# A change to a kernel

A Trainium2 kernel in Tile for eight cores. Each change is traced through the code before it is run; then its result is given, and at the end why.

## The inputs

From the reference program:

~~~python
D_MODEL = 2048
BATCH = 1
SEQ = 256
DEPTH = 2
ALPHA = (2.0 * DEPTH) ** 0.25
BETA = (8.0 * DEPTH) ** -0.25
LN_EPS = 1e-5
HEAD_DIM = 64
N_HEADS = D_MODEL // HEAD_DIM
N_KV = N_HEADS // 8
GROUP = N_HEADS // N_KV
WINDOW = 128
BLOCK = 128
QKV_DIM = (N_HEADS + 2 * N_KV) * HEAD_DIM
POOL_WINDOWS = (2, 4, 8, 16)
N_POOL_GROUPS = len(POOL_WINDOWS)
POOL_GC = D_MODEL // N_POOL_GROUPS
N_KEYS = 128
N_EXPERTS = N_KEYS * N_KEYS
PEER_HEADS = 8
PEER_TOPK = 16
PEER_DK = 128
PEER_CHUNK = 128
N_ATTN_LAYERS = (DEPTH + 1) // 2
N_POOL_LAYERS = DEPTH // 2
kernel_name = "hybrid_swa_pool_peer_deepnorm"
_drawn_inputs = setup_float32
def setup_float32(seed: int = 0) -> dict:
    key = jax.random.key(0)
    ks = jax.random.split(key, 14)
    f32 = jnp.float32
    x = jax.random.normal(ks[0], (BATCH, SEQ, D_MODEL), f32)
    w_qkv = jax.random.normal(ks[1], (N_ATTN_LAYERS, D_MODEL, QKV_DIM), f32) * D_MODEL ** -0.5
    col_scale = jnp.concatenate([jnp.ones(((N_HEADS + N_KV) * HEAD_DIM,), f32),
                                 jnp.full((N_KV * HEAD_DIM,), BETA, f32)])
    w_qkv = w_qkv * col_scale
    w_o = jax.random.normal(ks[2], (N_ATTN_LAYERS, N_HEADS * HEAD_DIM, D_MODEL), f32) * (
        (N_HEADS * HEAD_DIM) ** -0.5 * BETA)
    sinks = jax.random.normal(ks[3], (N_ATTN_LAYERS, N_HEADS), f32) * 0.5
    pool_w = jax.random.normal(ks[4], (N_POOL_LAYERS, N_POOL_GROUPS, POOL_GC, POOL_GC), f32) * (
        POOL_GC ** -0.5 * BETA)
    pool_scale = 1.0 + 0.02 * jax.random.normal(ks[5], (N_POOL_LAYERS, D_MODEL), f32)
    ln_gain = 1.0 + 0.02 * jax.random.normal(ks[6], (DEPTH, 2, D_MODEL), f32)
    ln_bias = 0.02 * jax.random.normal(ks[7], (DEPTH, 2, D_MODEL), f32)
    peer_w_query = jax.random.normal(ks[8], (DEPTH, D_MODEL, PEER_HEADS * 2 * PEER_DK), f32) * D_MODEL ** -0.5
    peer_sub_keys = jax.random.normal(ks[9], (DEPTH, PEER_HEADS, 2, N_KEYS, PEER_DK), f32) * PEER_DK ** -0.5
    peer_u = jax.random.normal(ks[10], (DEPTH, N_EXPERTS, D_MODEL), f32) * D_MODEL ** -0.5
    peer_v = jax.random.normal(ks[11], (DEPTH, N_EXPERTS, D_MODEL), f32) * (PEER_HEADS ** -0.5 * BETA)
    return {"x": x, "attn_w_qkv": w_qkv, "attn_w_o": w_o, "attn_sinks": sinks,
            "pool_w": pool_w, "pool_scale": pool_scale, "ln_gain": ln_gain, "ln_bias": ln_bias,
            "peer_w_query": peer_w_query, "peer_sub_keys": peer_sub_keys,
            "peer_u": peer_u, "peer_v": peer_v}
def setup_float32(seed=0):
    import zlib
    import numpy as np
    out = dict(_drawn_inputs(seed))
    spreads = {}
    factors = {'attn_sinks': 6.853, 'pool_scale': 18.957}
    for name, (base, spread) in spreads.items():
        noise = np.random.default_rng([zlib.crc32(name.encode()), seed]).standard_normal(out[name].shape)
        drawn = base * np.exp(spread * noise) if base else spread * noise
        out[name] = __import__('jax').numpy.asarray(drawn.astype(out[name].dtype))
    for name, factor in factors.items():
        out[name] = (out[name] * factor).astype(out[name].dtype)
    return out
def setup_inputs():
    return {k: jnp.asarray(v).astype(jnp.bfloat16) for k, v in setup_float32(0).items()}
~~~

## The kernel

This version passes the check below. Parts that the changes do not touch are left out, as marked.

~~~python
import numpy as np
import concourse.bass as bass
from concourse import mybir
from concourse.masks import make_identity
from concourse.kernels.custom_comms.mesh import (
    tile_mesh_allgather_device,
    tile_mesh_alltoall_device,
    tile_mesh_reducescatter_device,
)
BF = mybir.dt.bfloat16
F32 = mybir.dt.float32
U32 = mybir.dt.uint32
AF = mybir.ActivationFunctionType
OP = mybir.AluOpType
AX = mybir.AxisListType
CORES = ("core_a", "core_b", "hbm")
RG = [list(range(8))]
ALPHA = float((2.0 * 2) ** 0.25)
EPS = 1e-5
NEG = -3.0e38
def input_shard_spec():
    return {
        "attn_w_o": (None, CORES, None),
        "peer_w_query": (None, None, CORES),
        "peer_sub_keys": (None, CORES, None, None, None),
        "peer_u": (None, CORES, None),
        "peer_v": (None, CORES, None),
    }
def _slope_table():
    slopes = np.array([2.0 ** (-8.0 * (h + 1) / 32) for h in range(32)], np.float32)
    return np.stack([-slopes[4 * c:4 * c + 4].reshape(2, 2).T.reshape(4) for c in range(8)])
# ... lines 32 to 46 left out
def kernel(tc, ins, outs):
# ... lines 48 to 67 left out
    def bounded(v, lo, hi):
        return nc.s_assert_within(v, lo, hi, skip_runtime_bounds_check_because="partition_id is in range(8)")
# ... lines 70 to 75 left out
    ):
        def bank(pool, shape, dt=F32, tag="b"):
            return pool.tile(shape, dt, name="ps", tag=tag)
        loads = []
        DEPTH = [12288]
        def dep(d, ins):
            tc.add_manual_dep(d.ins, ins.name,
                              mybir.DependencyInfo(mybir.DependencyClass.Sync, mybir.DependencyReason.DATA),
                              reason="keep the DMA queues short for the exchanges")
        def ld(out, in_, small=False, size=4096, after=()):
            d = nc.sync.dma_start(out=out, in_=in_)
            for a in after:
                dep(d, a.ins)
            if small:
                return d
            total = (loads[-1][1] if loads else 0) + size
            old = [x for x, t in loads if t <= total - DEPTH[0]]
            if old:
                dep(d, old[-1])
            loads.append((d.ins, total))
            return d
        ident = per.tile([128, 128], BF, name="ident")
        make_identity(nc, ident[:])
        iotaT = per.tile([128, 128, 4], BF, name="iotaT")
        iotaR = per.tile([128, 128], BF, name="iotaR")
        mhalf = per.tile([128, 1], F32, name="mhalf")
        nc.vector.memset(mhalf[:], -0.5)
        res = [per.tile([128, 256], F32, name=f"res{h}") for h in range(2)]
        gb = {}
        blk = per.tile([128, 128], F32, name="blk")
        bt = per.tile([128, 3, 128], BF, name="bt")
        rc = per.tile([128, 2], F32, name="rc")
        pick = per.tile([128, 240], BF, name="pick")
        pair = per.tile([128, 2, 128], BF, name="pair")
        psc = per.tile([128, 512], BF, name="psc")
        pw = per.tile([128, 2, 512], BF, name="pw")
        UT = [[per.tile([128, 8, 512, 2], BF, name=f"ut{l}_{j}", tag=f"ut{j}") for j in range(4)]
              for l in range(2)]
        raws = {}
        def load_u(l, ch, between=(), halves=None, after=()):
            if halves:
                hv = [t[:].rearrange("q (e f) -> q e f", f=512) for t in halves]
            else:
# ... lines 119 to 121 left out
                else:
                    raw = per.tile([128, 8, 512], BF, name="raw", tag="raw", bufs=2)[:]
# ... lines 124 to 139 left out
        def flip_u(l, ch, parts=(0, 2)):
            dst = UT[l][ch // 2][:].bitcast(F32).rearrange("q c e o -> q c (e o)")
            n = 4 if parts == (0, 2) else 2
            for qt in parts:
                o = 256 * (ch % 2) + 64 * qt
                e = 2 * (qt % 2)
                rf = raws[l, ch][qt // 2].bitcast(F32)
                nc.vector.transpose(
                    dst[:, :, o:o + 32 * n].rearrange("q c (e j) -> q e c j", j=32),
                    rf[:, e:e + n, :].rearrange("q e (c i) -> q e c i", i=32),
                )
        def fq(l, ch, *parts):
            return lambda: flip_u(l, ch, parts or (0, 2))
        def load_wq(l):
            wq = per.tile([128, 8, 2, 256], BF, name="wq", tag="wq")
            src = ins["peer_w_query"][l].rearrange("(b c i p) n -> b i c p n", b=4, c=8, i=32, p=2)
            for b in range(4):
                for h in range(2):
                    ld(out=wq[32 * b:32 * b + 32, 4 * h:4 * h + 4], in_=src[b][:, 4 * h:4 * h + 4], size=2048)
            kn = per.tile([128, 2, 128], BF, name="kn", tag="kn")
            ld(out=kn[:], in_=ins["peer_sub_keys"][l, 0].rearrange("p n k -> n p k"))
            return wq, kn
        def flip_keys(kn):
            pt = bank(pm, [128, 2, 128], BF)
            for p in range(2):
                nc.tensor.transpose(pt[:, p, :], kn[:, p, :], ident[:])
            kT = per.tile([128, 2, 128], BF, name="keysT", tag="keysT")
            nc.vector.tensor_copy(kT[:], pt[:])
            return kT
        def load_gb(i, j):
            g = per.tile([128, 256], BF, name=f"g{i}{j}", tag=f"g{j}")
            b = per.tile([128, 256], BF, name=f"b{i}{j}", tag=f"b{j}")
            for dst, nm in ((g, "ln_gain"), (b, "ln_bias")):
                ld(
                    out=dst[:],
                    in_=ins[nm][i, j].rearrange("(dc f) -> dc f", f=256).unsqueeze(1).broadcast_to([8, 16, 256]),
                    small=True,
                )
            gb[i, j] = (g, b)
        def ln_steps(red_, half, i, j, fin, want_f32=True, on_pool=False):
            box = {}
            def fill(fills):
                for f in fills:
                    f()
            def s1():
                red = red_() if callable(red_) else red_
                z = box["z"] = per.tile([128, 256], F32, name="z", tag="z")
                st = box["st"] = per.tile([128, 6], F32, name="st", tag="st", bufs=2)
                sq = box["sq"] = per.tile([128, 256], F32, name="sq", tag="sq")
                if on_pool:
                    nc.gpsimd.tensor_scalar(out=z[:], in0=res[half][:], scalar1=ALPHA, scalar2=None, op0=OP.mult)
                    nc.gpsimd.tensor_tensor(out=z[:], in0=z[:], in1=red[:], op=OP.add)
                    nc.scalar.activation(sq[:], z[:], AF.Identity, accum_out=st[:, 0:1])
                    nc.scalar.activation(sq[:], z[:], AF.Square, accum_out=st[:, 1:2])
                    return
                nc.vector.scalar_tensor_tensor(out=z[:], in0=res[half][:], scalar=ALPHA, in1=red[:], op0=OP.mult,
                                               op1=OP.add, accum_out=st[:, 0:1])
                nc.vector.scalar_tensor_tensor(out=sq[:], in0=z[:], scalar=1.0, in1=z[:], op0=OP.mult,
                                               op1=OP.mult, accum_out=st[:, 1:2])
            def mm():
                st = box["st"]
                ps = box["ps"] = bank(pm, [128, 2])
                nc.tensor.matmul(ps[:, 0:1], blk[:], st[:, 0:1], start=True, stop=True)
                nc.tensor.matmul(ps[:, 1:2], blk[:], st[:, 1:2], start=True, stop=True)
            def s2(*fills):
                if "ps" not in box:
                    mm()
                z, st, sq, ps = box["z"], box["st"], box["sq"], box["ps"]
                g, b = gb[i, j]
                fill(fills[:1])
                nc.vector.tensor_scalar(out=st[:, 2:3], in0=ps[:, 0:1], scalar1=-1.0, scalar2=None, op0=OP.mult)
                nc.vector.tensor_scalar(out=st[:, 5:6], in0=st[:, 2:3], scalar1=ps[:, 0:1], scalar2=EPS, op0=OP.mult, op1=OP.add)
                nc.vector.tensor_tensor(out=st[:, 3:4], in0=ps[:, 1:2], in1=st[:, 5:6], op=OP.add)
                nc.gpsimd.tensor_tensor(out=st[:, 4:5], in0=st[:, 3:4], in1=mhalf[:], op=OP.pow)
                if on_pool:
                    xb = per.tile([128, 256], BF, name="xb", tag="xb", bufs=2)
                    nc.gpsimd.tensor_scalar(out=sq[:], in0=z[:], scalar1=st[:, 2:3], scalar2=st[:, 4:5], op0=OP.add,
                                            op1=OP.mult)
                    nc.gpsimd.tensor_tensor(out=sq[:], in0=sq[:], in1=g[:], op=OP.mult)
                    nc.gpsimd.tensor_tensor(out=xb[:], in0=sq[:], in1=b[:], op=OP.add)
                    fin(xb)
                    nc.gpsimd.tensor_tensor(out=res[half][:], in0=sq[:], in1=b[:], op=OP.add)
                    return
                nc.vector.scalar_tensor_tensor(out=sq[:], in0=z[:], scalar=st[:, 2:3], in1=g[:], op0=OP.add,
                                               op1=OP.mult)
                xb = per.tile([128, 256], BF, name="xb", tag="xb", bufs=2)
                nc.vector.scalar_tensor_tensor(out=xb[:], in0=sq[:], scalar=st[:, 4:5], in1=b[:], op0=OP.mult,
                                               op1=OP.add)
                fin(xb)
                if want_f32:
                    nc.gpsimd.tensor_scalar(out=res[half][:], in0=sq[:], scalar1=st[:, 4:5], scalar2=None, op0=OP.mult)
                    nc.gpsimd.tensor_tensor(out=res[half][:], in0=res[half][:], in1=b[:], op=OP.add)
                fill(fills[1:])
            return s1, s2, mm
        class Sends:
            def __init__(self, stream=None, **outs):
                self.outs = outs
                self.left = list(outs)
                self.cm = tc.collective(replica_groups=RG, shared_outs=[o[1] for o in outs.values()],
                                        sems=len(outs), stream=stream)
                self.cc = self.cm.__enter__()
                self.sems = dict(zip(outs, self.cc.sems))
            def send(self, name, in_, **kw):
                tile, ap = self.outs[name]
                inc = self.cc.remote_dma_broadcast_einops(ap, in_, remote_sem=self.sems[name], **kw)
                self.cc.wait_inc(self.sems[name], inc, acquire=[ap])
                self.left.remove(name)
                if not self.left:
                    self.cm.__exit__(None, None, None)
                return tile
        def xT_tile():
            xT = per.tile([128, 8, 4, 2, 16, 2], BF, name="xT", tag="x4", bufs=3)
            return xT, xT[:].rearrange("q r k d t p -> q r (k d t p)")
        def xc_tile(h):
            xc = xg[h] = per.tile([128, 256], BF, name=f"xg{h}")
            return xc, xc[:]
        def xn_tile():
            xn = per.tile([128, 8, 256], BF, name="xn", tag="x4", bufs=3)
            return xn, xn[:]
        def parts_tile():
            parts = per.tile([128, 8, 256], BF, name="parts", tag="x4", bufs=3)
            return parts, parts[:]
        def pr_tile():
            pr = per.tile([128, 3, 16], BF, name="pr", tag="pr", bufs=2)
            return pr, pr[:]
        def G_tile():
            G = per.tile([128, 8, 16, 16], BF, name="G", tag="G")
            return G, G[:].rearrange("q r n t -> q r (n t)")
        def yr_tile(tag="red", bufs=1):
            yr = per.tile([128, 2, 256], BF, name="yr", tag=tag, bufs=bufs)
            return yr, yr[:]
        grp_of = {}
        xg = [None, None]
        def gather_T(xb, key):
            xl = per.tile([128, 4, 2, 16, 2], BF, name="xl", tag="xl", bufs=2)
            nc.vector.transpose(
                xl[:].bitcast(F32).rearrange("q k d t o -> q (k d t o)"),
                xb[:].bitcast(F32),
            )
            return grp_of[key].send(key, xl[:].rearrange("q k d t p -> q (k d t p)"), repeat="R q f -> S q R f")
        def scatter_cols(xb, key):
            return grp_of[key].send(key, xb[:], rearrange="R (S t) f -> S (R t) f", sizes=dict(S=8, t=16))
        def open_sends(stream=None, **outs):
            g = Sends(stream, **outs)
            for k in outs:
                grp_of[k] = g
        def reduce_scatter(big):
            red = per.tile([128, 256], BF, name="red", tag="red")
            tile_mesh_reducescatter_device(tc, red[:], big[:], "R (S t) (dc f) -> S (dc t) f",
                                           sizes=dict(S=8, t=16, dc=8, f=256), replica_groups=RG)
            return red
        def exchange(big, key):
            return grp_of[key].send(key, big[:], rearrange="R (S t) (dc f) -> S (dc t) R f",
                                    sizes=dict(S=8, t=16, dc=8, f=256))
        def add_up(parts, pool):
            ps = bank(pool, [128, 256])
            for r in range(8):
                nc.tensor.matmul(ps[:], ident[:], parts[:, r, :], start=r == 0, stop=r == 7)
            return ps
        evacs = []
        def evac_rows(accs, both=True):
            big = per.tile([128, 2048], BF, name="big", tag="big")
            evacs.clear()
            for n in range(4):
                if both and n % 2 == 0:
                    evacs.append(nc.vector.tensor_copy(big[:, 512 * n:512 * n + 512], accs[n][:]))
                else:
                    evacs.append(nc.scalar.copy(big[:, 512 * n:512 * n + 512], accs[n][:]))
            return big
        def interleave(main, side):
            todo = sorted(side)
            for i, m in enumerate(main):
                while todo and todo[0] * 2 <= i:
                    for f in side[todo.pop(0)]:
                        f()
                m()
            for k in todo:
                for f in side[k]:
                    f()
        xT_of = {}
        ENG = mybir.EngineType
        order = tc.manual_schedule(engines={ENG.PE, ENG.DVE, ENG.Activation, ENG.Pool, ENG.SP})
        order.__enter__()
        with tc.sbuf_pool(name="att", bufs=1) as att:
            xs = [att.tile([128, 2048], BF, name=f"x{h}") for h in range(2)]
            slp = att.tile([128, 4], F32, name="slp")
# ... lines 326 to 328 left out
            wqa = att.tile([128, 16, 256], BF, name="wqa")
            for g in range(2):
                ld(out=wqa[:, 8 * g:8 * g + 8, :], in_=wsrc[:, 8 * g:8 * g + 8, bass.ds(pid * 256, 256)], small=True)
            wka = att.tile([128, 16, 128], BF, name="wka")
            ld(out=wka[:, :, 0:64], in_=wsrc[:, :, bass.ds(bounded(2048 + (pid >> 1) * 64, 2048, 2240), 64)], small=True)
            dist = att.tile([128, 256], F32, name="dist")
# ... lines 335 to 340 left out
            bias = att.tile([128, 2, 4, 256], BF, name="bias")
            bval = att.tile([128, 4, 256], F32, name="bval")
            for s in range(4):
                nc.vector.tensor_scalar(out=bval[:, s, :], in0=dist[:], scalar1=slp[:, s:s + 1], scalar2=None, op0=OP.mult)
            nc.scalar.copy(bias[:, 0], bval[:])
            snk = att.tile([128, 2, 2], BF, name="snk")
            ld(out=snk[:].rearrange("q a b -> q (a b)"),
               in_=ins["attn_sinks"][:, bass.ds(pid * 4, 4)].broadcast_to([128, 4]), small=True)
            wva = att.tile([128, 16, 64], BF, name="wva")
            ld(out=wva[:], in_=wsrc[:, :, bass.ds(bounded(2304 + (pid >> 1) * 64, 2304, 2496), 64)], small=True)
            ld(out=xs[1][:], in_=ins["x"][0, 128:256, :])
            wo = att.tile([128, 2, 2048], BF, name="wo")
# ... lines 353 to 355 left out
            resb = att.tile([128, 2, 256], BF, name="resb")
            def ld_res(h):
                ld(out=resb[:, h, :],
                   in_=ins["x"][0, bass.ds(pid * 16 + 128 * h, 16), :].rearrange("t (dc f) -> dc t f", f=256), small=True)
# ... lines 360 to 365 left out
            warm = att.tile([128, 2], BF, name="warm")
            nc.vector.memset(warm[:], 0.0)
            warmed = att.tile([128, 8, 2], BF, name="warmed")
# ... lines 369 to 373 left out
            wexp = att.tile([128, 1], F32, name="wexp")
            nc.scalar.activation(wexp[:], mhalf[:], AF.Exp)
            parts0 = per.tile([128, 2048], BF, name="parts0", tag="x4", bufs=3)
            open_sends(**{f"p0{n}": (parts0, parts0[:, 512 * n:512 * n + 512]) for n in range(4)}, xT00=xT_tile())
            xT = [att.tile([128, 16, 128], BF, name=f"xTa{h}") for h in range(2)]
            xps = {}
            def flip_x(h, pool):
                xps[h] = []
                for g in range(2):
                    pt = bank(pool, [128, 8, 128], BF)
                    for k in range(8):
                        nc.tensor.transpose(pt[:, k, :], xs[h][:, 128 * (8 * g + k):128 * (8 * g + k) + 128], ident[:])
                    xps[h].append(pt)
            def evac_x(h, eng):
                for g in range(2):
                    dst = xT[h][:, 8 * g:8 * g + 8, :]
                    if eng[g] == "v":
                        nc.vector.tensor_copy(dst, xps[h][g][:])
                    else:
                        nc.scalar.copy(dst, xps[h][g][:])
            snf = att.tile([128, 4], F32, name="snf")
            qT = [att.tile([128, 2, 128], BF, name=f"qT{h}") for h in range(2)]
            kT = att.tile([128, 256], BF, name="kTa")
            vv = att.tile([128, 2, 128], BF, name="vv")
            def att_q(h, halves=(0, 1)):
                if 0 in halves:
                    box["pq", h] = bank(pacc, [128, 2, 128])
                pq = box["pq", h]
                for g in halves:
                    for m in range(2):
                        for k in range(8 * g, 8 * g + 8):
                            nc.tensor.matmul(pq[:, m, :], wqa[:, k, 128 * m:128 * m + 128], xT[h][:, k, :],
                                             start=(m, k) == (0, 0), stop=(m, k) == (1, 15))
                if 1 in halves:
                    nc.scalar.mul(qT[h][:], pq[:], 0.125)
            def att_k(h):
                pk = bank(pacc, [128, 128])
                for k in range(16):
                    nc.tensor.matmul(pk[:], wka[:, k, :], xT[h][:, k, :],
                                     start=k == 0, stop=k == 15)
                nc.vector.tensor_copy(kT[:, 128 * h:128 * h + 128], pk[:])
            def att_v(h):
                pv = bank(pacc, [128, 128])
                for k in range(16):
                    nc.tensor.matmul(pv[:], xT[h][:, k, :], wva[:, k, :].unsqueeze(1).broadcast_to([128, 2, 64]),
                                     start=k == 0, stop=k == 15)
                nc.scalar.copy(vv[:, h, :], pv[:])
            box = {}
            def scores(h):
                W = 128 * (h + 1)
                s0 = 256 - W
                sc = att.tile([128, 4, W], F32, name=f"sc{h}")
                mx = att.tile([128, 6, 4], F32, name=f"mx{h}")
                pss = []
                for par in range(2):
                    ps = bank(pm, [128, 2, W])
                    for hl in range(2):
                        nc.tensor.matmul(ps[:], ident[:], bias[:, hl, 2 * par:2 * par + 2, s0:256], start=hl == 0, stop=False)
                    for hp in range(2):
                        nc.tensor.matmul(ps[:, hp, :], qT[h][64 * par:64 * par + 64, hp, :],
                                         kT[64 * par:64 * par + 64, 0:W], start=False, stop=hp == 1)
                    nc.vector.tensor_reduce(out=mx[:, 0, 2 * par:2 * par + 2], in_=ps[:], axis=AX.X, op=OP.max)
                    pss.append(ps)
                nc.vector.tensor_tensor(out=mx[:, 0, :], in0=mx[:, 0, :], in1=snf[:], op=OP.max)
                nc.vector.tensor_scalar(out=mx[:, 1, :], in0=mx[:, 0, :], scalar1=-1.0, scalar2=None, op0=OP.mult)
                nc.vector.tensor_tensor(out=mx[:, 2, :], in0=snf[:], in1=mx[:, 0, :], op=OP.subtract)
                box[h] = (sc, mx, pss)
            def exps(h):
                sc, mx, pss = box[h]
                for s in range(4):
                    nc.scalar.activation(sc[:, s, :], pss[s // 2][:, s % 2, :], AF.Exp, bias=mx[:, 1, s:s + 1],
                                         accum_out=mx[:, 3, s:s + 1])
                nc.scalar.activation(mx[:, 4, :], mx[:, 2, :], AF.Exp)
            def norm(h):
                W = 128 * (h + 1)
                sc, mx, pss = box[h]
                nc.vector.tensor_tensor(out=mx[:, 3, :], in0=mx[:, 3, :], in1=mx[:, 4, :], op=OP.add)
                nc.vector.reciprocal(mx[:, 5, :], mx[:, 3, :])
                pb = att.tile([128, 4, W], BF, name=f"pb{h}")
                for s in range(4):
                    if h == 0 or s % 2 == 0:
                        nc.vector.tensor_scalar(out=pb[:, s, :], in0=sc[:, s, :], scalar1=mx[:, 5, s:s + 1],
                                                scalar2=None, op0=OP.mult)
                    else:
                        nc.scalar.mul(pb[:, s, :], sc[:, s, :], mx[:, 5, s:s + 1])
                box["pb", h] = pb
            def probs(h):
                pb = box["pb", h]
                pT = box["pT", h] = att.tile([128, h + 1, 4, 128], BF, name=f"pT{h}")
                for blkk in range(h + 1):
                    pt = bank(pm, [128, 4, 128], BF)
                    for s in range(4):
                        nc.tensor.transpose(pt[:, s, :], pb[:, s, 128 * blkk:128 * blkk + 128], ident[:])
                    nc.scalar.copy(pT[:, blkk], pt[:])
            def heads(h):
                pT = box["pT", h]
                oT = box["oT", h] = att.tile([128, 2, 128], BF, name=f"oT{h}")
                po = [bank(pm, [128, 2, 128]) for _ in range(2)]
                for par in range(2):
                    for blkk in range(h + 1):
                        nc.tensor.matmul(po[par][:], vv[:, blkk, :], pT[:, blkk, 2 * par:2 * par + 2], start=blkk == 0, stop=blkk == h)
                nc.scalar.copy(oT[0:64], po[0][0:64])
                nc.vector.tensor_copy(oT[64:128], po[1][64:128])
            reds = {}
            def att_out(h):
                oT = box["oT", h]
                accs = []
                for n in range(4):
                    a = bank(pacc, [128, 512])
                    for hp in range(2):
                        nc.tensor.matmul(a[:], oT[:, hp, :], wo[:, hp, 512 * n:512 * n + 512], start=hp == 0, stop=hp == 1)
                    accs.append(a)
                if h:
                    reds[h] = reduce_scatter(evac_rows(accs, both=False))
                    return
                big = per.tile([128, 2048], BF, name="big", tag="big")
                for n in range(4):
                    nc.scalar.copy(big[:, 512 * n:512 * n + 512], accs[n][:])
                    reds[n, 0] = grp_of[f"p0{n}"].send(f"p0{n}", big[:, 512 * n:512 * n + 512],
                                                       rearrange="R (S t) f -> S (R t) f", sizes=dict(S=8, t=16))
            def fin_T(l, h):
                def f(xb):
                    xT_of[l, h] = gather_T(xb, f"xT{l}{h}")
                return f
            def spin(n):
                ps = bank(ph, [128, 512])
                for _ in range(n):
                    nc.tensor.matmul(ps[:], ident[:], wo[:, 0, 0:512], start=True, stop=True)
            flip_x(0, pm)
            evac_x(0, "va")
            nc.vector.tensor_tensor(out=bias[:, 1], in0=bval[:], in1=bias[:, 0], op=OP.subtract)
            att_q(0)
            nc.vector.tensor_copy(wka[:, :, 64:128], wka[:, :, 0:64])
            att_k(0)
            nc.vector.tensor_copy(snf[:].rearrange("q (par hp) -> q par hp", hp=2), snk[:].rearrange("q hp par -> q par hp"))
            scores(0)
            exps(0)
            norm(0)
            att_v(0)
            flip_x(1, ph)
            evac_x(1, "av")
            probs(0)
            att_q(1, (0,))
            heads(0)
            att_out(0)
            att_q(1, (1,))
            zps = bank(ph, [128, 256])
            def take(blocks):
                for n in blocks:
                    for d in (2 * n, 2 * n + 1):
                        nc.tensor.matmul(zps[:], pick[:, 112 - 16 * d:240 - 16 * d], parts0[:, 256 * d:256 * d + 256],
                                         start=d == 0, stop=d == 7)
                return zps
            lnA = ln_steps(lambda: take((2, 3)), 0, 0, 0, fin_T(0, 0))
            for h in range(2):
                nc.gpsimd.tensor_copy(res[h][:], resb[:, h, :])
            flip_u(0, 0)
            load_u(0, 4)
            att_k(1)
            scores(1)
            exps(1)
            take((0, 1))
            att_v(1)
            lnA[0]()
            norm(1)
            lnA[2]()
            spin(3)
            probs(1)
            lnA[1]()
            spin(3)
            heads(1)
            spin(2)
            att_out(1)
            for qt in range(4):
                flip_u(0, 1, (qt,))
            load_u(0, 5)
            keysT0 = flip_keys(kn0)
            open_sends("route", xT01=xT_tile(), pr00=pr_tile(), G00=G_tile(), pr01=pr_tile())
            lnB = ln_steps(reds[1], 1, 0, 0, fin_T(0, 1))
            flip_u(0, 2)
        with tc.sbuf_pool(name="vp", bufs=1, reuse_waits="tile") as vp:
            V = [[vp.tile([128, 2048], BF, name=f"v0_{n}", tag=f"v{n}") for n in range(16)], []]
            V_ORDER = [list(range(16)), list(range(4, 16)) + list(range(4))]
            def load_v(l, a=0, b=16, after=()):
                for n in V_ORDER[l][a:b]:
                    for e in range(2):
                        ld(out=V[l][n][:, 1024 * e:1024 * e + 1024],
                           in_=ins["peer_v"][l, 128 * n:128 * n + 128, 1024 * e:1024 * e + 1024], after=after)
                        after = ()
            class Route:
                def __init__(self, l, h, wq, keysT):
                    self.l, self.h, self.wq, self.keysT = l, h, wq, keysT
                    self.ohs = {}
                def qs(self):
                    self.q()
                    self.s()
                def q(self):
                    xT = xT_of[self.l, self.h]
                    pq = bank(pm, [128, 2, 128])
                    for p in range(2):
                        for k in range(16):
                            c, par = k // 2, k % 2
                            nc.tensor.matmul(pq[:, p, :], self.wq[:, c, par, 128 * p:128 * p + 128],
                                             xT[:, :, c % 4, c // 4, :, par], start=k == 0, stop=k == 15)
                    qs = self.qT = per.tile([128, 2, 128], BF, name="qs", tag="qs", bufs=2)
                    nc.scalar.copy(qs[:], pq[:])
                def s(self):
                    qs = self.qT
                    ps = self.ps = bank(pm, [128, 2, 128])
                    for p in range(2):
                        nc.tensor.matmul(ps[:, p, :], qs[:, p, :], self.keysT[:, p, :], start=True, stop=True)
                def top1(self, sides=(0, 1)):
                    ps = self.ps
                    if 0 in sides:
                        self.sv = per.tile([128, 2, 16], F32, name="sv", tag="sv", bufs=2)
                        self.si = per.tile([128, 2, 16], U32, name="si", tag="si", bufs=2)
                        self.w = per.tile([128, 2, 128], F32, name="w", tag="w", bufs=1)
                    sv, si, w = self.sv, self.si, self.w
                    for p in sides:
                        nc.vector.max(out=sv[:, p, 0:8], in_=ps[:, p, :])
                        nc.vector.match_replace(out=w[:, p, :], in_to_replace=sv[:, p, 0:8], in_values=ps[:, p, :], imm_value=NEG)
                        nc.vector.max(out=sv[:, p, 8:16], in_=w[:, p, :])
                        nc.vector.max_index(out=si[:, p, 0:8], in_max=sv[:, p, 0:8], in_values=ps[:, p, :])
                        nc.vector.max_index(out=si[:, p, 8:16], in_max=sv[:, p, 8:16], in_values=w[:, p, :])
                def top2(self):
                    sv, si = self.sv, self.si
                    cd = per.tile([128, 256], F32, name="cd", tag="cd", bufs=1)
                    nc.vector.tensor_tensor(
                        out=cd[:].rearrange("q (a b) -> q a b", b=16),
                        in0=sv[:, 0, :].unsqueeze(2).broadcast_to([128, 16, 16]),
                        in1=sv[:, 1, :].unsqueeze(1).broadcast_to([128, 16, 16]), op=OP.add)
                    bst = per.tile([128, 20], F32, name="bst", tag="bst", bufs=2)
                    pos = per.tile([128, 16], U32, name="pos", tag="pos", bufs=2)
                    cd2 = per.tile([128, 256], F32, name="cd2", tag="w", bufs=1)
                    nc.vector.max(out=bst[:, 0:8], in_=cd[:])
                    nc.vector.match_replace(out=cd2[:], in_to_replace=bst[:, 0:8], in_values=cd[:], imm_value=NEG)
                    nc.vector.max(out=bst[:, 8:16], in_=cd2[:])
                    ex = per.tile([128, 16], F32, name="ex", tag="ex", bufs=2)
                    nc.vector.tensor_scalar(out=bst[:, 16:17], in0=bst[:, 0:1], scalar1=-0.5, scalar2=None, op0=OP.mult)
                    th = per.tile([128, 2, 16], F32, name="th", tag="th", bufs=1)
                    nc.scalar.activation(th[:, 0, :], bst[:, 0:16], AF.Tanh, bias=bst[:, 16:17], scale=0.5)
                    nc.vector.max_index(out=pos[:, 0:8], in_max=bst[:, 0:8], in_values=cd[:])
                    nc.vector.max_index(out=pos[:, 8:16], in_max=bst[:, 8:16], in_values=cd2[:])
                    ij = per.tile([128, 2, 16], U32, name="ij", tag="ij", bufs=2)
                    nc.vector.tensor_scalar(out=ij[:, 0, :], in0=pos[:], scalar1=4, scalar2=None, op0=OP.logical_shift_right)
                    nc.vector.tensor_scalar(out=ij[:, 1, :], in0=pos[:], scalar1=15, scalar2=None, op0=OP.bitwise_and)
                    ijb = per.tile([128, 2, 2, 16], BF, name="ijb", tag="ijb", bufs=2)
                    nc.vector.tensor_copy(ijb[:, 0], ij[:])
                    nc.vector.tensor_copy(ijb[:, 1], si[:])
                    eq = per.tile([128, 2, 16, 16], BF, name="eq", tag="eq", bufs=1)
                    nc.vector.tensor_tensor(out=eq[:], in0=iotaR[:, 0:16].unsqueeze(1).unsqueeze(1).broadcast_to([128, 2, 16, 16]),
                                            in1=ijb[:, 0].unsqueeze(3).broadcast_to([128, 2, 16, 16]), op=OP.is_equal)
                    nc.vector.tensor_scalar(out=th[:, 1, :], in0=th[:, 0, :], scalar1=-1.0, scalar2=1.0, op0=OP.mult, op1=OP.add)
                    nc.vector.reciprocal(th[:, 1, :], th[:, 1, :])
                    nc.vector.scalar_tensor_tensor(out=ex[:], in0=th[:, 0, :], scalar=1.0, in1=th[:, 1, :], op0=OP.add,
                                                   op1=OP.mult, accum_out=bst[:, 17:18])
                    nc.vector.reciprocal(bst[:, 18:19], bst[:, 17:18])
                    pk = self.pk = per.tile([128, 48], BF, name="pk", tag="pk", bufs=2)
                    nc.vector.tensor_tensor(out=eq[:], in0=eq[:],
                                            in1=ijb[:, 1].unsqueeze(2).broadcast_to([128, 2, 16, 16]), op=OP.mult)
                    nc.vector.tensor_scalar(out=pk[:, 32:48], in0=ex[:], scalar1=bst[:, 18:19], scalar2=None, op0=OP.mult)
                    with nc.allow_low_precision("one-hot sums of integers up to 127 are exact in bf16"):
                        nc.vector.tensor_reduce(out=pk[:, 0:32].rearrange("q (p k) -> q p k", k=16), in_=eq[:], axis=AX.X, op=OP.add)
                def picks(self):
                    pp = bank(pm, [48, 128], BF)
                    nc.tensor.transpose(pp[:], self.pk[:], ident[:])
                    pks = per.tile([48, 128], BF, name="pks", tag="pks", bufs=2)
                    nc.vector.tensor_copy(pks[:], pp[:])
                    key = f"pr{self.l}{self.h}"
                    self.pr = grp_of[key].send(key, pks[:], rearrange="R (x k) (S t) -> S (R k) x t",
                                               sizes=dict(x=3, k=16, S=8, t=16))
                def g(self, tg, pool):
                    self.oh(tg)
                    self.gm(tg, pool)
                def oh(self, tg):
                    pr = self.pr
                    o1 = per.tile([128, 128, 4], BF, name="o1", tag="o1", bufs=2)
                    o2 = per.tile([128, 128, 4], BF, name="o2", tag="o2", bufs=2)
                    ix = [pr[:, i, 4 * tg:4 * tg + 4].unsqueeze(1).broadcast_to([128, 128, 4]) for i in range(3)]
                    nc.vector.tensor_tensor(out=o2[:], in0=iotaT[:], in1=ix[1], op=OP.is_equal)
                    nc.vector.tensor_tensor(out=o1[:], in0=iotaT[:], in1=ix[0], op=OP.is_equal)
                    nc.vector.tensor_tensor(out=o2[:], in0=o2[:], in1=ix[2], op=OP.mult)
                    self.ohs[tg] = (o1, o2)
                def gm(self, tg, pool):
                    if tg == 0:
                        self.Gs = (per.tile([128, 8, 16, 16], BF, name="Gs", tag="x4", bufs=3) if self.h == 1
                                   else per.tile([128, 8, 16, 16], BF, name="Gs", tag="big"))
                    Gs = self.Gs
                    o1, o2 = self.ohs.pop(tg)
                    pg = bank(pool, [128, 4, 128])
                    for t in range(4):
                        nc.tensor.matmul(pg[:, t, :], o2[:, :, t], o1[:, :, t], start=True, stop=True)
                    dst = Gs[:, :, :, 4 * tg:4 * tg + 4].rearrange("q s n t -> q (s n) t")
                    self.last = nc.scalar.copy(dst, pg[:].rearrange("q t n -> q n t"))
                    if tg == 3:
                        key = f"G{self.l}{self.h}"
                        src = Gs[:].rearrange("q s n t -> q s (n t)")
                        if key in grp_of:
                            self.G = grp_of[key].send(key, src, rearrange="R P S F -> S P R F")
                        else:
                            self.G, dst = G_tile()
                            tile_mesh_alltoall_device(tc, dst, src, replica_groups=RG, stream="route")
            class Experts:
                def __init__(self, l, h, r, groups=(0, 4, 8, 12, 16)):
                    self.l, self.h, self.r, self.groups = l, h, r, groups
                    self.a = None
                def h_piece(self, n, half):
                    xT = xT_of[self.l, self.h]
                    if n == 0 and half == 0:
                        self.a = per.tile([128, 16, 128], BF, name="a", tag="a", bufs=2)
                    g0 = max(g for g in self.groups if g <= n)
                    g1 = min(g for g in self.groups if g > n)
                    if n == g0 and half == 0:
                        self.hp = bank(ph, [128, 4, 128])
                    for k in range(8 * half, 8 * half + 8):
                        c, par = k // 2, k % 2
                        nc.tensor.matmul(self.hp[:, n - g0, :], UT[self.l][n // 4][:, c, 128 * (n % 4):128 * (n % 4) + 128, par],
                                         xT[:, :, c % 4, c // 4, :, par], start=k == 0, stop=k == 15)
                    if n == g1 - 1 and half == 1:
                        nc.scalar.activation(self.a[:, g0:g1, :], self.hp[:, 0:g1 - g0, :], AF.Gelu)
                def apply(self, n4):
                    G = self.r.G
                    av = self.a[:, 4 * n4:4 * n4 + 4, :].rearrange("q n (r t) -> q n r t", t=16)
                    nc.vector.tensor_tensor(out=av, in0=av,
                                            in1=G[:, :, 4 * n4:4 * n4 + 4, :].rearrange("q r n t -> q n r t"), op=OP.mult)
                def v_piece(self, i, half):
                    n = V_ORDER[self.l][i]
                    if i == 0 and half == 0:
                        self.accs = [bank(pacc, [128, 512]) for _ in range(4)]
                    for d in (2 * half, 2 * half + 1):
                        nc.tensor.matmul(self.accs[d][:], self.a[:, n, :], V[self.l][n][:, 512 * d:512 * d + 512],
                                         start=i == 0, stop=i == 15)
                def fin(self, **kw):
                    big = evac_rows(self.accs, **kw)
                    if (self.l, self.h) != (0, 0):
                        return reduce_scatter(big)
                    parts = exchange(big, "parts1")
                    return lambda: add_up(parts, pm)
                def hs(self):
                    return [lambda n=n, h=h: self.h_piece(n, h) for n in range(16) for h in range(2)]
                def vs(self):
                    return [lambda n=n, h=h: self.v_piece(n, h) for n in range(16) for h in range(2)]
            def fin_nat(h):
                def f(xb):
                    scatter_cols(xb, f"xn{h}")
                return f
            pbox = {}
            def pool1(h):
                pmx = bank(ph, [128, 2, 128])
                for k in range(2):
                    nc.tensor.matmul(pmx[:, k, :], xg[h][:, 128 * k:128 * k + 128], bt[:, h, :], start=True, stop=h == 0)
                    if h == 1:
                        nc.tensor.matmul(pmx[:, k, :], xg[0][:, 128 * k:128 * k + 128], bt[:, 2, :], start=False, stop=True)
                mT = pbox[h] = per.tile([128, 2, 128], BF, name="mT", tag="o1", bufs=2)
                nc.scalar.copy(mT[:], pmx[:])
            def pool2(h):
                mT = pbox[h]
                py = bank(pm, [128, 512])
                for k in range(2):
                    nc.tensor.matmul(py[:], mT[:, k, :], pw[:, k, :], start=k == 0, stop=k == 1)
                yb = per.tile([128, 2, 256], BF, name="yb", tag="o2", bufs=2)
                nc.vector.scalar_tensor_tensor(out=yb[:].rearrange("q a b -> q (a b)"), in0=py[:], scalar=rc[:, h:h + 1], in1=psc[:], op0=OP.mult, op1=OP.mult)
                yr = grp_of[f"yr{h}"].send(f"yr{h}", yb[:], rearrange="R (S t) j f -> S (R t) j f", sizes=dict(S=8, t=16))
                def both():
                    ps = bank(pm, [128, 256])
                    for j in range(2):
                        nc.tensor.matmul(ps[:], pair[:, j, :], yr[:, j, :], start=j == 0, stop=j == 1)
                    return ps
                lnp[h] = ln_steps(both, h, 1, 0, fin_T(1, h))
            lnp = {}
            lnv = {}
            lnf = {}
            def put_out(h, xo, parts=1):
                n = 8 // parts
                for p in range(parts):
                    (nc.scalar if p % 2 else nc.sync).dma_start(out=out[0, 128 * h:128 * h + 128, 256 * n * p:256 * n * p + 256 * n],
                                      in_=xo[:, n * p:n * p + n, :].rearrange("q a b -> q (a b)"))
            def store0(xb):
                xo0, dst = xn_tile()
                tile_mesh_allgather_device(tc, dst, xb[:], "R (dc t) f -> S (R t) dc f", sizes=dict(dc=8, t=16),
                                           replica_groups=RG)
                put_out(0, xo0)
# ... lines 756 to 759 left out
            def small_loads():
                load_gb(0, 1)
                ld(out=bt[:], in_=bt_t[bass.ds(pid, 1)].rearrange("o p a t -> (o p) a t"), small=True)
                ld(out=rc[:], in_=rc_t[bass.ds(pid, 1)].rearrange("o p a -> (o p) a"), small=True)
                ld(out=pair[:], in_=pair_t[:, :, :], small=True)
                ld(out=psc[:], in_=ins["pool_scale"][:, bass.ds(grp * 512, 512)].broadcast_to([128, 512]), small=True)
                ld(
                    out=pw[:],
                    in_=ins["pool_w"][0, bass.ds(grp, 1), bass.ds(bounded((pid & 1) * 256, 0, 256), 256), :]
                    .rearrange("o (k p) n -> p (o k) n", p=128))
            def fu(l, ch, nxt=None):
                def f():
                    flip_u(l, ch)
                    if nxt is not None:
                        load_u(l, nxt)
                return f
            hA, hB = eA.hs(), eB.hs()
            nx = {}
            def next_wq():
                nx["wq"], nx["kn"] = load_wq(1)
            def next_keys():
                nx["keysT"] = flip_keys(nx["kn"])
            def ev(out_, e, l, h, j, fin, both=True, **kw):
                out_[h] = ln_steps(e.fin(both=both), h, l, j, fin, **kw)
            rA.q()
            DEPTH[0] = 16384
# ... lines 786 to 794 left out
            interleave(hB[:20], {
                0.5: [rB.s],
                3.5: [rA.picks, fq(0, 5, 2, 3), lambda: load_u(0, 7), lambda: load_v(0, 7, 16)],
                7: [lambda: rA.g(0, pacc)],
                8: [lambda: rA.g(1, pacc)],
                8.5: [lambda: rA.g(2, pacc)],
                9.5: [lambda: rA.g(3, pacc), fu(0, 6), fu(0, 7), lambda: load_u(1, 0), lambda: load_u(1, 1)],
            })
            interleave(hA[22:], {
# ... lines 804 to 806 left out
            interleave(eA.vs(), {
                0: [rB.top1, rB.top2],
                9: [rB.picks, lambda: open_sends("route", G01=G_tile(), parts1=parts_tile())],
                12.5: [lambda: rB.g(0, pm)],
                13.5: [lambda: rB.g(1, pm)],
                14: [lambda: rB.g(2, pm)],
# ... lines 813 to 822 left out
            def route1():
                r1.append(Route(1, 0, nx["wq"], nx["keysT"]))
                r1.append(Route(1, 1, nx["wq"], nx["keysT"]))
                r1[0].q()
            def more_v():
                V[1].extend(vp.tile([128, 2048], BF, name=f"v1_{n}", tag=f"v{n}") for n in range(16))
                load_v(1, 0, 8)
            spare = [vp.tile([128, 2048], BF, name=f"spare{n}", tag=f"v{n}") for n in range(4)]
# ... lines 831 to 850 left out
                                           yr1=yr_tile("raw", 2), xT11=xT_tile(), pr11=pr_tile())],
# ... lines 852 to 879 left out
            bigB = per.tile([128, 2048], BF, name="big", tag="big")
            redB = per.tile([128, 256], BF, name="redB", tag="raw", bufs=2)
            nc.vector.memset(redB[96:128, :], 0.0)
            partsB = per.tile([128, 2, 256], BF, name="partsB", tag="o1", bufs=2)
            xo1 = xn_tile()[0]
            zps = bank(ph, [128, 256])
            z = per.tile([128, 256], F32, name="z", tag="z")
            st = per.tile([128, 6], F32, name="st", tag="st", bufs=2)
            sq = per.tile([128, 256], F32, name="sq", tag="sq")
# ... lines 889 to 926 left out
            xb = per.tile([128, 256], BF, name="xb", tag="xb", bufs=2)
# ... lines 928 to 934 left out
~~~

## The check

Each version is built for the chip and then run in the instruction-level simulator with its race detector on. The run must end, and the outputs must be finite and agree with the reference within bounds. A version can fail by a data race, a semaphore race, a deadlock, NaN or inf, wrong values, a read of memory that it has not written, or a refusal by the build. The simulator fills memory that was never written with NaN and refuses most reads of bytes that still belong to an earlier tile. Tile gives a tile its slot at its first write; tiles of one tag take their slots in the order in which the code first writes them, while other ready work may be reordered; a deadlock over slots is found when the kernel is built.

## Change 1, to the kernel above

~~~diff
--- before.py
+++ after.py
@@ -434,37 +434,46 @@
                                          kT[64 * par:64 * par + 64, 0:W], start=False, stop=hp == 1)
                     nc.vector.tensor_reduce(out=mx[:, 0, 2 * par:2 * par + 2], in_=ps[:], axis=AX.X, op=OP.max)
                     pss.append(ps)
-                nc.vector.tensor_tensor(out=mx[:, 0, :], in0=mx[:, 0, :], in1=snf[:], op=OP.max)
-                nc.vector.tensor_scalar(out=mx[:, 1, :], in0=mx[:, 0, :], scalar1=-1.0, scalar2=None, op0=OP.mult)
-                nc.vector.tensor_tensor(out=mx[:, 2, :], in0=snf[:], in1=mx[:, 0, :], op=OP.subtract)
+                    r = slice(2 * par, 2 * par + 2)
+                    nc.vector.tensor_tensor(out=mx[:, 0, r], in0=mx[:, 0, r], in1=snf[:, r], op=OP.max)
+                    nc.vector.tensor_scalar(out=mx[:, 1, r], in0=mx[:, 0, r], scalar1=-1.0, scalar2=None, op0=OP.mult)
+                    nc.vector.tensor_tensor(out=mx[:, 2, r], in0=snf[:, r], in1=mx[:, 0, r], op=OP.subtract)
                 box[h] = (sc, mx, pss)
             def exps(h):
                 sc, mx, pss = box[h]
                 for s in range(4):
                     nc.scalar.activation(sc[:, s, :], pss[s // 2][:, s % 2, :], AF.Exp, bias=mx[:, 1, s:s + 1],
                                          accum_out=mx[:, 3, s:s + 1])
-                nc.scalar.activation(mx[:, 4, :], mx[:, 2, :], AF.Exp)
-            def norm(h):
+                    if s % 2:
+                        nc.scalar.activation(mx[:, 4, s - 1:s + 1], mx[:, 2, s - 1:s + 1], AF.Exp)
+            def norm(h, pars=(0, 1)):
                 W = 128 * (h + 1)
                 sc, mx, pss = box[h]
-                nc.vector.tensor_tensor(out=mx[:, 3, :], in0=mx[:, 3, :], in1=mx[:, 4, :], op=OP.add)
-                nc.vector.reciprocal(mx[:, 5, :], mx[:, 3, :])
-                pb = att.tile([128, 4, W], BF, name=f"pb{h}")
-                for s in range(4):
-                    if h == 0 or s % 2 == 0:
-                        nc.vector.tensor_scalar(out=pb[:, s, :], in0=sc[:, s, :], scalar1=mx[:, 5, s:s + 1],
-                                                scalar2=None, op0=OP.mult)
-                    else:
-                        nc.scalar.mul(pb[:, s, :], sc[:, s, :], mx[:, 5, s:s + 1])
-                box["pb", h] = pb
+                if 0 in pars:
+                    box["pb", h] = att.tile([128, 4, W], BF, name=f"pb{h}")
+                pb = box["pb", h]
+                for par in pars:
+                    r = slice(2 * par, 2 * par + 2)
+                    nc.vector.tensor_tensor(out=mx[:, 3, r], in0=mx[:, 3, r], in1=mx[:, 4, r], op=OP.add)
+                    nc.vector.reciprocal(mx[:, 5, r], mx[:, 3, r])
+                    for s in (2 * par, 2 * par + 1):
+                        if (h, s) == (1, 3):
+                            nc.scalar.mul(pb[:, s, :], sc[:, s, :], mx[:, 5, s:s + 1])
+                        else:
+                            nc.vector.tensor_scalar(out=pb[:, s, :], in0=sc[:, s, :], scalar1=mx[:, 5, s:s + 1],
+                                                    scalar2=None, op0=OP.mult)
             def probs(h):
                 pb = box["pb", h]
                 pT = box["pT", h] = att.tile([128, h + 1, 4, 128], BF, name=f"pT{h}")
+                pts = [bank(pacc if h else pm, [128, 4, 128], BF) for _ in range(h + 1)]
+                for s in range(4):
+                    for blkk in range(h + 1):
+                        nc.tensor.transpose(pts[blkk][:, s, :], pb[:, s, 128 * blkk:128 * blkk + 128], ident[:])
                 for blkk in range(h + 1):
-                    pt = bank(pm, [128, 4, 128], BF)
-                    for s in range(4):
-                        nc.tensor.transpose(pt[:, s, :], pb[:, s, 128 * blkk:128 * blkk + 128], ident[:])
-                    nc.scalar.copy(pT[:, blkk], pt[:])
+                    if blkk:
+                        nc.vector.tensor_copy(pT[:, blkk], pts[blkk][:])
+                    else:
+                        nc.scalar.copy(pT[:, blkk], pts[blkk][:])
             def heads(h):
                 pT = box["pT", h]
                 oT = box["oT", h] = att.tile([128, 2, 128], BF, name=f"oT{h}")
@@ -524,7 +533,7 @@
                         nc.tensor.matmul(zps[:], pick[:, 112 - 16 * d:240 - 16 * d], parts0[:, 256 * d:256 * d + 256],
                                          start=d == 0, stop=d == 7)
                 return zps
-            lnA = ln_steps(lambda: take((2, 3)), 0, 0, 0, fin_T(0, 0))
+            lnA = ln_steps(lambda: take(range(4)), 0, 0, 0, fin_T(0, 0))
             for h in range(2):
                 nc.gpsimd.tensor_copy(res[h][:], resb[:, h, :])
             flip_u(0, 0)
@@ -532,10 +541,9 @@
             att_k(1)
             scores(1)
             exps(1)
-            take((0, 1))
-            att_v(1)
             lnA[0]()
             norm(1)
+            att_v(1)
             lnA[2]()
             spin(3)
             probs(1)
~~~

### Trace

1. The hunks in order.
 - `scores`: three DVE ops on `mx` rows 0, 1, 2 move inside the `par` loop and act on columns `r = slice(2 * par, 2 * par + 2)`.
 - `exps`: the sink Exp into `mx` row 4 is split into two pieces, after s=1 and s=3.
 - `norm`: new `pars` argument; `pb` is made once and kept in `box`; add and reciprocal go per pair; only (h, s) = (1, 3) stays on ScalarE.
 - `probs`: all PSUM tiles are named first, from `pacc` for h=1 and `pm` for h=0; s becomes the outer loop; the block 1 copy moves to DVE.
 - `lnA`: its lambda becomes `take(range(4))`.
 - Main line: `take((0, 1))` goes; `att_v(1)` moves behind `lnA[0]()` and `norm(1)`.

2. Does `scores` still fill every `mx` element before use? For par=0, r is 0:2: `tensor_reduce` writes `mx[:, 0, 0:2]`, the max takes `snf[:, 0:2]`, rows 1 and 2 get columns 0:2. For par=1 the same happens with 2:4. `snf` is arranged as `"q (par hp) -> q par hp"`, so column 2*par+hp matches `ps[:, hp, :]`. The union is 0:4 for both h. The max is in place with equal input and output patterns, and Tile generates the semaphore between dependent DVE ops. All SBUF inputs start at partition 0, so the quadrant rule is not engaged. The column ranges close this.

3. Does `exps` read the right sinks? s=0 and s=1 use `pss[0]` with biases `mx[:, 1, 0]` and `mx[:, 1, 1]`; after s=1, `mx[:, 4, 0:2]` is Exp of `mx[:, 2, 0:2]`. s=2 and s=3 use `pss[1]`; after s=3 columns 2:4 follow. Row 3 gets one accumulator column per s. Could ScalarE read a bank while DVE reads it? The s=0 activation needs `mx[:, 1, 0:1]`, which follows DVE's reduction of that bank, and the PSUM page's bank × quadrant rule is met: DVE's second reduction is in another bank.

4. `norm`, first trip (h=0): the default `pars=(0, 1)` contains 0, so `box["pb", h]` is set before `pb = box["pb", h]`. par=0 adds and inverts columns 0:2, then s=0 and s=1 are scaled on DVE; par=1 does s=2, 3. For h=1, s=0, 1, 2 are on DVE and s=3 is `nc.scalar.mul` with `mx[:, 5, 3:4]`, whose reciprocal was issued just before. The operands are SBUF tiles and [128, 1] scalars, legal on both engines. All four rows of `pb` are written with W = 256, as the transposes read them.

5. `probs(0)`: `pts` has one `pm` tile, four transposes at s=0..3, and a ScalarE copy, so only the form of the code changes. `probs(1)`: two `pacc` tiles of 4*128 bf16 = 1024 bytes per partition, each within one bank. First writes fall at (s=0, blkk=0) and then (s=0, blkk=1), in tile order. The last trip is s=3, blkk=1, columns 128:256 of `pb` row 3.
 Could interleaving two banks damage data? The PSUM page says a 2-byte transpose clears the written bits of its bank and overwrites; bits are cleared, not bytes, and nothing accumulates here. Each run is 128 even-count aligned elements. The copies start after the tile's transposes and are on different banks: ScalarE on `pts[0]`, DVE on `pts[1]`. DVE may read PSUM as bf16 and writes SBUF `pT[:, 1]`. `pT` blocks 0 and 1 are both written before `heads(1)`.

6. Can the `pacc` slots deadlock? The pool depth is in lines left out, but `self.accs = [bank(pacc, [128, 512]) for _ in range(4)]` holds four at once, so at least four exist. In order after `att_out(0)` come the `att_k(1)` tile, the `att_v(1)` tile, `pts[0]`, `pts[1]`, then four accumulators. The `att_q(1)` tile, split around `att_out(0)`, is released by `nc.scalar.mul(qT[h][:], pq[:], 0.125)`, ahead of `scores(1)`. `pts` therefore waits on earlier evacuations only. All are issued earlier on their queues. `att_out(1)` then waits on the two `pT` copies, issued before it.

7. With the manual schedule keeping program order, does a cycle arise across queues from the new order?
 - PE: `att_k(1)`, `scores(1)`, eight `take` matmuls, `att_v(1)`, `lnA[2]` matmuls, spin, `probs(1)`.
 - DVE: `scores(1)`, `lnA[0]` z and sq, `norm(1)`, the `pT` block 1 copy, `lnA[1]`.
 - ScalarE: `exps(1)`, the s=3 multiply, the `vv` copy, the `pT` block 0 copy.
 `take` needs `parts0`, whose sends come from `att_out(0)`, earlier on every core. z needs `take`; `norm(1)` follows; the multiply needs the reciprocal; `vv` needs only PE and its turn. `lnA[2]` needs `st`, already produced by z and sq. The DVE copy needs transposes, which need `pb`. Every arrow points to something earlier.

8. `pm` slots: `scores(1)` holds two until `exps(1)`; the `lnA[2]` tile takes one until `lnA[1]`; `heads(1)` takes two. If the pool has only two, the second `po` waits for DVE's reads in `lnA[1]`, which precede `heads(1)`'s copy on DVE and need nothing of `po`. Moving `probs(1)` to `pacc` takes two requests off `pm` between these. In `ph`, `zps` is first written at `take` and read by z before the spins; spin tiles have no reader to wait for.

9. Is the sum in `zps` whole? `take(range(4))` gives n=0..3, d = 0,1 / 2,3 / 4,5 / 6,7, with start at d=0 and stop at d=7 in one unbroken chain. `s1` calls `red_()` once, and the removed `take((0, 1))` leaves no second start. The blocks' arrival waits stay with `self.cc.wait_inc(self.sems[name], inc, acquire=[ap])`, which the diff does not touch. `pick[:, 112 - 16 * d:240 - 16 * d]` at d=7 is 0:128 and at d=0 is 112:240, inside 240.

10. `att_v(1)` still writes `vv[:, 1, :]` before `heads(1)` reads it; `xT[1]` and `wva` were ready earlier. It uses its own bank, so its chain does not meet `zps`'s bits. SBUF allocation is unchanged.

11. Weighing: no fault was met on any traced path. The riskiest new access is `probs(1)` in `pacc` with DVE evacuating `pts[1]` ahead of `lnA[1]`; `nc.vector.tensor_copy(pT[:, blkk], pts[blkk][:])` depends only on transposes whose slots and inputs come from earlier work, which closes it. The forecast is that the version passes.

Verdict before the run: it passes the check (chance of passing: 92 in 100).

### Result

The version passed the check.

## Why change 1 passed

A near version deadlocked:

~~~text
concourse.bass_interp.DeadlockException: Deadlock detected!
Tile ps_579 (needed by I-581, InstMatmult from kernel.py::471) is waiting for a slot of tag 'b' of pool 'pm' (bufs=2); all of that tag's slots are held by ps_570, ps_578.
Tile raw_647 (needed by I-648, InstDMACopy from kernel.py::86) is waiting for a slot of tag 'raw' (without tag= or offset=, a tile's tag is its name) of pool 'per' (bufs=2); all of that tag's slots are held by raw_190, raw_477.
If the tiles on a line above must be live at the same time, raise bufs= for their tag or give some of them another tag.
[cut]
~~~

From that version to this one:

~~~diff
--- before.py
+++ after.py
@@ -466,5 +466,5 @@
                 pb = box["pb", h]
                 pT = box["pT", h] = att.tile([128, h + 1, 4, 128], BF, name=f"pT{h}")
-                pts = [bank(pm, [128, 4, 128], BF) for _ in range(h + 1)]
+                pts = [bank(pacc if h else pm, [128, 4, 128], BF) for _ in range(h + 1)]
                 for s in range(4):
                     for blkk in range(h + 1):
~~~

The risky place is `probs(1)`. With `s` outermost, both `pts` tiles are live at once, and `pts[0]` cannot be freed until its `s=3` transpose is issued and its copy has run. It sits between `lnA[2]()`, which writes the statistics tile from `bank(pm, [128, 2])`, and `lnA[1]()`, which reads it. That tile therefore also stays live across `probs(1)`: three tiles.

The message gives `pm` `bufs=2`. In the near version, `bank(pm, [128, 4, 128], BF)` asks `pm` for both `pts`. Likely `ps_570` is the statistics tile, `ps_578` is `pts[0]` and `ps_579` is `pts[1]`. The blocked transpose stops PE before `pts[0]` is complete. The DVE copy of `pts[1]` stands ahead of the reads in `lnA[1]()`, so neither slot is freed. The `raw_647` line is likely a consequence: the `raw` tiles are freed by later DVE flips.

The line `pts = [bank(pacc if h else pm, [128, 4, 128], BF) for _ in range(h + 1)]` leaves one `pm` tile across that interval. Earlier evacuations free the `pacc` slots. The older passing `probs` finished and copied one `pt` before the next, so statistics plus one `pt` fitted in two.

The rule comes from the message: tiles that must be live together need that many slots.

The trace in hindsight. Step 8 decided it: it follows `pm` with two slots from `lnA[2]` through `lnA[1]` and notes that `pacc` takes two requests off `pm` between them. Step 6 closes the `pacc` side. Step 8 does not spell out that three `pm` tiles would otherwise be live at once.



Steps 6 and 8 rested on pool depths not printed in the code. The near version's message settles `pm` at 2, and the pass settles that `pacc` is deep enough for this order. The run settles nothing about bank conflicts on the chip.

To carry over. When a loop interchange makes PSUM tiles that were used one after another live together, count them with every tile of the same pool and tag whose write comes before and whose last read comes after. If that count exceeds `bufs`, check whether every release waits for the blocked instruction, either on its queue or through a copy that another queue must run first.
